# A change to a kernel

A Trainium2 kernel in Tile. Each change is traced through the code before it is run; then its result is given, and at the end why.

## The inputs

From the reference program:

~~~python
D_MODEL = 1024
BATCH = 1
SEQ = 512
DEPTH = 2
DEC_BATCH = 8
DEC_SEQ = 1
PAST_LEN = 4096
PAGE_SIZE = 128
EXPAND = 2
D_A = D_MODEL
D_B = D_MODEL
D_AB = D_A + D_B
CONV_A_WIDTH = 31
CONV_B_WIDTH = 3
D_C = EXPAND * D_MODEL
N_C_HEADS = 8
C_HEAD_DIM = D_C // N_C_HEADS
CHUNK = 128
N_EVEN = (DEPTH + 1) // 2
N_ODD = DEPTH // 2
AB_SPLITS = (D_A, 2 * D_A, 2 * D_A + D_B, 2 * D_A + 2 * D_B, 2 * D_A + 3 * D_B)
AB_IN = 2 * D_A + 3 * D_B + D_AB
C_IN = 3 * D_C
DEEPNORM_ALPHA = (2 * DEPTH) ** 0.25
DEEPNORM_BETA = (8 * DEPTH) ** -0.25
LN_EPS = 1e-5
kernel_name = "hybrid_conformer_shortconv_chunkgmlp_decode_step"
_drawn_inputs = setup_inputs
def setup_inputs(seed: int = 0) -> dict:
    key = jax.random.key(seed)
    ks = jax.random.split(key, 20)
    f32 = jnp.float32
    nrm = lambda k, shape, s: jax.random.normal(k, shape, f32) * s
    return {
        "x_prompt": nrm(ks[0], (BATCH, SEQ, D_MODEL), 1.0),
        "x_sample": nrm(ks[1], (DEC_BATCH, DEC_SEQ, D_MODEL), 1.0),
        "cache_conv_a": nrm(ks[2], (N_EVEN, DEC_BATCH, CONV_A_WIDTH - 1, D_A), 0.5),
        "cache_conv_b": nrm(ks[3], (N_EVEN, DEC_BATCH, CONV_B_WIDTH - 1, D_B), 1.0),
        "w_in_ab": nrm(ks[4], (N_EVEN, D_MODEL, AB_IN), D_MODEL ** -0.5),
        "conv_a_w": nrm(ks[5], (N_EVEN, CONV_A_WIDTH, D_A), CONV_A_WIDTH ** -0.5),
        "conv_a_b": nrm(ks[6], (N_EVEN, D_A), 0.02),
        "norm_a_g": 1.0 + nrm(ks[7], (N_EVEN, D_A), 0.05),
        "norm_a_b": nrm(ks[8], (N_EVEN, D_A), 0.02),
        "conv_b_w": nrm(ks[9], (N_EVEN, CONV_B_WIDTH, D_B), CONV_B_WIDTH ** -0.5),
        "w_out_ab": nrm(ks[10], (N_EVEN, D_AB, D_MODEL), DEEPNORM_BETA * D_AB ** -0.5),
        "w_in_c": nrm(ks[11], (N_ODD, D_MODEL, C_IN), D_MODEL ** -0.5),
        "w_s_c": nrm(ks[12], (N_ODD, N_C_HEADS, CHUNK, CHUNK), CHUNK ** -0.5),
        "b_s_c": 1.0 + nrm(ks[13], (N_ODD, N_C_HEADS, CHUNK), 0.1),
        "norm_v_g": 1.0 + nrm(ks[14], (N_ODD, D_C), 0.05),
        "norm_v_b": nrm(ks[15], (N_ODD, D_C), 0.02),
        "w_out_c": nrm(ks[16], (N_ODD, D_C, D_MODEL), DEEPNORM_BETA * D_C ** -0.5),
        "ln_g": 1.0 + nrm(ks[17], (DEPTH, D_MODEL), 0.05),
        "ln_b": nrm(ks[18], (DEPTH, D_MODEL), 0.02),
    }
def setup_inputs(seed=0):
    import zlib
    import numpy as np
    out = dict(_drawn_inputs(seed))
    spreads = {}
    factors = {'conv_a_b': 8.0, 'norm_a_g': 8.0, 'norm_a_b': 31.193, 'b_s_c': 3.692, 'norm_v_b': 2.752}
    for name, (base, spread) in spreads.items():
        noise = np.random.default_rng([zlib.crc32(name.encode()), seed]).standard_normal(out[name].shape)
        drawn = base * np.exp(spread * noise) if base else spread * noise
        out[name] = __import__('jax').numpy.asarray(drawn.astype(out[name].dtype))
    for name, factor in factors.items():
        out[name] = (out[name] * factor).astype(out[name].dtype)
    return out
~~~

## The kernel

This version passes the check below.

~~~python
import math
from contextlib import ExitStack
import concourse.bass as bass
import concourse.tile as tile
from concourse import mybir
from concourse._compat import with_exitstack
from concourse.masks import make_identity
F32 = mybir.dt.float32
F32R = mybir.dt.float32r
AF = mybir.ActivationFunctionType
ALU = mybir.AluOpType
AX = mybir.AxisListType
P = 128
D = 1024
E2 = 2048
SEQ = 512
NS = 8
T = SEQ + NS
TH = T // 2
KT = 8
WA = 31
WB = 3
PADA = WA - 1
PADB = WB - 1
NH = 8
NC = 4
ALPHA = 4.0 ** 0.25
EPS = 1e-5
PA_W = 0
PA_B = 31
PA_G = 32
PA_BB = 33
PB_W = 34
LN0_G, LN0_B, LN1_G, LN1_B = 37, 38, 39, 40
NPA = 41
LEAD = 5
@with_exitstack
def decoder_kernel(
    ctx: ExitStack,
    tc: tile.TileContext,
    xT: bass.AP,
    wu: bass.AP,
    cache_a: bass.AP,
    cache_b: bass.AP,
    pa_in: bass.AP,
    pv_in: bass.AP,
    wsT_in: bass.AP,
    bs_in: bass.AP,
    ws00_in: bass.AP,
    y_out: bass.AP,
    cap_out: bass.AP,
    cas_out: bass.AP,
    cbp_out: bass.AP,
    cbs_out: bass.AP,
    vs_out: bass.AP,
):
    nc = tc.nc
    const = ctx.enter_context(tc.tile_pool(name="const", bufs=1))
    slots = ctx.enter_context(tc.tile_pool(name="slots", bufs=1))
    wpool = ctx.enter_context(tc.tile_pool(name="wpool", bufs=1))
    tpool = ctx.enter_context(tc.tile_pool(name="tpool", bufs=1))
    tiny = ctx.enter_context(tc.tile_pool(name="tiny", bufs=1))
    zps = ctx.enter_context(tc.tile_pool(name="zps", bufs=3, space=bass.MemoryType.PSUM))
    mps = ctx.enter_context(tc.tile_pool(name="mps", bufs=2, space=bass.MemoryType.PSUM))
    def xs_slot(dt, name):
        return slots.tile([P, T], dt, tag="X", name=name, bufs=16)
    def y_slot(dt, name, n=T):
        return slots.tile([P, n], dt, tag="Y", name=name, bufs=17)
    def ab_slot(name):
        return slots.tile([P, T], F32, tag="AB", name=name, bufs=16)
    def tmp(name):
        return tpool.tile([P, T], F32, tag="T", name=name, bufs=9)
    def zt(name):
        return zps.tile([P, 2, 512], F32, tag="z", name=name)
    def mt(name):
        return mps.tile([P, 512], F32, tag="m", name=name)
    def zh(z):
        return z[:, :, :TH]
    def two(t):
        return t.rearrange("p (a b) -> p a b", a=2)
    def hs(h):
        return slice(h * TH, (h + 1) * TH)
    xh, xl = [], []
    for k in range(KT):
        x = tmp(f"x_{k}")
        nc.sync.dma_start(x, xT[:, k, :])
        h = xs_slot(F32R, f"xh_{k}")
        nc.scalar.copy(h, x)
        lo = xs_slot(F32R, f"xl_{k}")
        nc.vector.tensor_tensor(lo, x, h.bitcast(F32), op=ALU.subtract)
        xh.append(h)
        xl.append(lo)
    n_units = wu.shape[0]
    units = []
    def load_unit(wtag=("W", 12)):
        n = len(units)
        raw = wpool.tile([P, KT, P], F32, tag="raw", name=f"raw_{n}", bufs=3)
        nc.sync.dma_start(raw, wu[n])
        hi = wpool.tile([P, KT, P], F32R, tag=wtag[0], name=f"whi_{n}", bufs=wtag[1])
        nc.scalar.copy(hi, raw)
        lo = wpool.tile([P, KT, P], F32R, tag=wtag[0], name=f"wlo_{n}", bufs=wtag[1])
        nc.vector.tensor_tensor(lo, raw, hi.bitcast(F32), op=ALU.subtract)
        units.append((hi, lo))
    EXTRA = set()
    for base in (64, 128):
        EXTRA.update((base + 6, base + 7))
    def unit(n):
        while len(units) < min(n + 1 + LEAD, n_units):
            load_unit(("M", 4) if len(units) in EXTRA else ("W", 12))
        return units[n]
    def mm(ps, w, ah, al, h):
        hi, lo = w
        for k in range(KT):
            for j, (a, b) in enumerate(((hi, ah), (lo, ah), (hi, al))):
                nc.tensor.matmul(
                    ps,
                    a[:, k, :],
                    b[k][:, hs(h)],
                    start=(k == 0 and j == 0),
                    stop=(k == KT - 1 and j == 2),
                )
    def mm2(z, w, ah, al):
        hi, lo = w
        for k in range(KT):
            for h in range(2):
                for j, (a, b) in enumerate(((hi, ah), (lo, ah), (hi, al))):
                    nc.tensor.matmul(
                        z[:, h, :TH],
                        a[:, k, :],
                        b[k][:, hs(h)],
                        start=(k == 0 and j == 0),
                        stop=(k == KT - 1 and j == 2),
                    )
    unit(0)
    pa = const.tile([P, KT, NPA], F32, name="pa")
    nc.gpsimd.dma_start(pa, pa_in)
    pv = const.tile([P, 2 * KT, 2], F32, name="pv")
    nc.gpsimd.dma_start(pv, pv_in)
    ws00 = const.tile([P, NH], F32, name="ws00")
    nc.gpsimd.dma_start(ws00, ws00_in)
    ones_d = const.tile([P, P], F32, name="ones_d")
    nc.gpsimd.memset(ones_d, 1.0 / D)
    ident = const.tile([P, P], F32, name="ident")
    make_identity(nc, ident)
    eps = const.tile([P, 1], F32, name="eps")
    nc.gpsimd.memset(eps, EPS)
    neg_half = const.tile([P, NS], F32, name="neg_half")
    nc.gpsimd.memset(neg_half, -0.5)
    xs = []
    for j in range(2):
        t = wpool.tile([P, 4, NS, WA], F32, tag="M", name=f"xs_{j}", bufs=4)
        nc.gpsimd.dma_start(t, cache_a[:, 4 * j : 4 * j + 4])
        xs.append(t)
    xb = tiny.tile([P, KT, NS, WB], F32, name="xb")
    nc.gpsimd.dma_start(xb, cache_b)
    cA, sB = [], []
    apads, chs = [], []
    BG = 100000
    def background():
        return tc.high_priority(-BG)
    def conv_pair(pair):
        with background():
            for i in pair:
                nc.scalar.activation(
                    cA[i][:, :SEQ],
                    apads[i][:, 0:SEQ],
                    AF.Identity,
                    scale=pa[:, i, PA_W : PA_W + 1],
                    bias=pa[:, i, PA_B : PA_B + 1],
                )
            for j in range(1, WA):
                for i in pair:
                    nc.vector.scalar_tensor_tensor(
                        cA[i][:, :SEQ],
                        apads[i][:, j : j + SEQ],
                        pa[:, i, PA_W + j : PA_W + j + 1],
                        cA[i][:, :SEQ],
                        op0=ALU.mult,
                        op1=ALU.add,
                    )
    n = 0
    for i in range(KT):
        z = zt(f"z_gate{i}")
        mm2(z, unit(n), xh, xl)
        n += 1
        sg = tmp(f"sg_{i}")
        nc.scalar.activation(two(sg), zh(z), AF.Sigmoid)
        z = zt(f"z_val{i}")
        mm2(z, unit(n), xh, xl)
        n += 1
        ap = y_slot(F32, f"apad_{i}", PADA + T)
        apads.append(ap)
        nc.gpsimd.memset(ap[:, :PADA], 0.0)
        nc.vector.tensor_tensor(two(ap[:, PADA:]), zh(z), two(sg), op=ALU.mult)
        nc.gpsimd.tensor_copy(xs[i // 4][:, i % 4, :, PADA], ap[:, PADA + SEQ :])
        nc.gpsimd.dma_start(cap_out[:, i, :], ap[:, SEQ : SEQ + PADA])
        cA.append(ab_slot(f"cA_{i}"))
        if i % 2 == 1:
            conv_pair((i - 1, i))
        z = zt(f"z_c{i}")
        mm2(z, unit(n), xh, xl)
        n += 1
        c = tmp(f"c_{i}")
        nc.scalar.copy(two(c), zh(z))
        z = zt(f"z_h{i}")
        mm2(z, unit(n), xh, xl)
        n += 1
        ch = y_slot(F32, f"ch_{i}", PADB + T)
        chs.append(ch)
        nc.gpsimd.memset(ch[:, :PADB], 0.0)
        nc.vector.tensor_tensor(two(ch[:, PADB:]), zh(z), two(c), op=ALU.mult)
        nc.gpsimd.tensor_copy(xb[:, i, :, PADB], ch[:, PADB + SEQ :])
        nc.gpsimd.dma_start(cbp_out[:, i, :], ch[:, SEQ : SEQ + PADB])
        s = ab_slot(f"sB_{i}")
        sB.append(s)
        nc.scalar.mul(s[:, :SEQ], ch[:, 0:SEQ], pa[:, i, PB_W : PB_W + 1])
        for j in range(1, WB):
            nc.vector.scalar_tensor_tensor(
                s[:, :SEQ],
                ch[:, j : j + SEQ],
                pa[:, i, PB_W + j : PB_W + j + 1],
                s[:, :SEQ],
                op0=ALU.mult,
                op1=ALU.add,
            )
    nc.gpsimd.dma_start(cbs_out, xb)
    prodb = tmp("prodb")[:, : KT * NS * WB].rearrange("p (a b c) -> p a b c", a=KT, b=NS)
    nc.vector.tensor_tensor(
        prodb,
        xb,
        pa[:, :, None, PB_W : PB_W + WB].to_broadcast([P, KT, NS, WB]),
        op=ALU.mult,
    )
    sbs = tiny.tile([P, KT, NS], F32, name="sbs")
    nc.vector.tensor_reduce(sbs, prodb, axis=AX.X, op=ALU.add)
    for i in range(KT):
        nc.gpsimd.tensor_copy(sB[i][:, SEQ:], sbs[:, i, :])
    with background():
        for j in range(2):
            nc.gpsimd.dma_start(cas_out[:, 4 * j : 4 * j + 4], xs[j])
            proda = wpool.tile([P, 4, NS, WA], F32, tag="M", name=f"proda_{j}", bufs=4)
            nc.vector.tensor_tensor(
                proda,
                xs[j],
                pa[:, 4 * j : 4 * j + 4, None, PA_W : PA_W + WA].to_broadcast([P, 4, NS, WA]),
                op=ALU.mult,
            )
            cas = tiny.tile([P, 4, NS], F32, name=f"cas_{j}")
            nc.vector.tensor_reduce(cas, proda, axis=AX.X, op=ALU.add)
            for i in range(4 * j, 4 * j + 4):
                nc.scalar.activation(
                    cA[i][:, SEQ:], cas[:, i - 4 * j, :], AF.Identity, bias=pa[:, i, PA_B : PA_B + 1]
                )
    def col_stats(dst, src, func, bias=0.0):
        for h in range(2):
            m = mt("st")
            nc.tensor.matmul(m[:, :TH], ones_d, src[:, hs(h)], start=True, stop=True)
            nc.scalar.activation(dst[:, hs(h)], m[:, :TH], func, bias=bias)
    with background():
        tot = tmp("tot_a")
        nc.vector.tensor_tensor(tot, cA[0], cA[1], op=ALU.add)
        for i in range(2, KT):
            nc.vector.tensor_tensor(tot, tot, cA[i], op=ALU.add)
        mean = tmp("mean_a")
        col_stats(mean, tot, AF.Copy)
        ssq = None
        for i in range(KT):
            nc.vector.tensor_tensor(cA[i], cA[i], mean, op=ALU.subtract)
            sq = tmp(f"sq_a{i}")
            nc.scalar.activation(sq, cA[i], AF.Square)
            if ssq is None:
                ssq = sq
            else:
                nc.vector.tensor_tensor(ssq, ssq, sq, op=ALU.add)
        rstd = tmp("rstd_a")
        col_stats(rstd, ssq, AF.Sqrt, bias=eps)
        nc.vector.reciprocal(rstd, rstd)
        for i in range(KT):
            nc.vector.tensor_tensor(cA[i], cA[i], rstd, op=ALU.mult)
            nc.scalar.activation(
                cA[i],
                cA[i],
                AF.Silu,
                scale=pa[:, i, PA_G : PA_G + 1],
                bias=pa[:, i, PA_BB : PA_BB + 1],
            )
    for i in range(KT):
        z = zt(f"z_post{i}")
        mm2(z, unit(n), xh, xl)
        n += 1
        nc.vector.tensor_tensor(two(sB[i]), zh(z), two(sB[i]), op=ALU.mult)
    def gated(br, tag):
        nonlocal n
        yh, yl = [], []
        for i in range(KT):
            z = zt(f"z_g{tag}{i}")
            mm2(z, unit(n), xh, xl)
            n += 1
            g = tmp(f"silu_{tag}{i}")
            nc.scalar.activation(two(g), zh(z), AF.Silu)
            nc.vector.tensor_tensor(g, g, br[i], op=ALU.mult)
            h = y_slot(F32R, f"yh_{tag}{i}")
            nc.scalar.copy(h, g)
            lo = y_slot(F32R, f"yl_{tag}{i}")
            nc.vector.tensor_tensor(lo, g, h.bitcast(F32), op=ALU.subtract)
            yh.append(h)
            yl.append(lo)
        return yh, yl
    yh, yl = gated(sB, "b")
    res = []
    for d in range(KT):
        xr = tmp(f"xr_{d}")
        nc.sync.dma_start(xr, xT[:, d, :])
        z = zt(f"z_o{d}")
        mm2(z, unit(n), yh, yl)
        n += 1
        r = ab_slot(f"r_{d}")
        nc.vector.scalar_tensor_tensor(two(r), two(xr), ALPHA, zh(z), op0=ALU.mult, op1=ALU.add)
        res.append(r)
    yh, yl = gated(cA, "a")
    def out_half(base, h, yh, yl, res, lnc, done):
        c = hs(h)
        tot = tpool.tile([P, TH], F32, tag="S", name=f"tot_{base}_{h}", bufs=4)
        for d in range(KT):
            z = zt(f"z_p{base}_{h}_{d}")
            mm(z[:, 0, :TH], unit(base + d), yh, yl, h)
            nc.vector.tensor_tensor(res[d][:, c], z[:, 0, :TH], res[d][:, c], op=ALU.add)
            if d == 1:
                nc.vector.tensor_tensor(tot, res[0][:, c], res[1][:, c], op=ALU.add)
            elif d > 1:
                nc.vector.tensor_tensor(tot, tot, res[d][:, c], op=ALU.add)
        def norm():
            m = mt(f"mean_{base}_{h}")
            nc.tensor.matmul(m[:, :TH], ones_d, tot, start=True, stop=True)
            ssq = None
            for d in range(KT):
                nc.vector.tensor_tensor(res[d][:, c], res[d][:, c], m[:, :TH], op=ALU.subtract)
                sq = tpool.tile([P, TH], F32, tag="S", name=f"sq_{base}_{h}_{d}", bufs=4)
                nc.scalar.activation(sq, res[d][:, c], AF.Square)
                if ssq is None:
                    ssq = sq
                else:
                    nc.vector.tensor_tensor(ssq, ssq, sq, op=ALU.add)
            m = mt(f"var_{base}_{h}")
            nc.tensor.matmul(m[:, :TH], ones_d, ssq, start=True, stop=True)
            rstd = tpool.tile([P, TH], F32, tag="S", name=f"rstd_{base}_{h}", bufs=4)
            nc.scalar.activation(rstd, m[:, :TH], AF.Sqrt, bias=eps)
            nc.vector.reciprocal(rstd, rstd)
            for d in range(KT):
                nc.vector.tensor_tensor(res[d][:, c], res[d][:, c], rstd, op=ALU.mult)
                nc.scalar.activation(
                    res[d][:, c],
                    res[d][:, c],
                    AF.Identity,
                    scale=pa[:, d, lnc : lnc + 1],
                    bias=pa[:, d, lnc + 1 : lnc + 2],
                )
                done(d, h)
        return norm
    x1h = [None] * KT
    x1l = [None] * KT
    def split_x1(d, h):
        c = hs(h)
        if h == 0:
            x1h[d] = xs_slot(F32R, f"x1h_{d}")
            x1l[d] = xs_slot(F32R, f"x1l_{d}")
        nc.scalar.copy(x1h[d][:, c], res[d][:, c])
        nc.vector.tensor_tensor(
            x1l[d][:, c], res[d][:, c], x1h[d][:, c].bitcast(F32), op=ALU.subtract
        )
    out_half(n, 0, yh, yl, res, LN0_G, split_x1)()
    out_half(n, 1, yh, yl, res, LN0_G, split_x1)()
    n += KT
    wt = wpool.tile([P, NH, P], F32, tag="M", name="wt", bufs=4)
    nc.gpsimd.dma_start(wt, wsT_in)
    bs = wpool.tile([P, NH, P], F32, tag="M", name="bs", bufs=4)
    nc.gpsimd.dma_start(bs, bs_in)
    nc.gpsimd.affine_select(
        wt, wt, pattern=[[0, NH], [1, P]], compare_op=ALU.is_ge, fill=0.0, base=0, channel_multiplier=-1
    )
    NV = 2 * KT
    NVF = 6
    vt = [None] * NV
    vtok = [None] * NV
    vs = tiny.tile([P, NV, NS], F32, name="vs")
    stats = tiny.tile([P, NC, NV, 6], F32, name="stats")
    def v_evac(i, ps, h):
        nc.scalar.activation(vt[i][:, hs(h)], ps, AF.Gelu_apprx_tanh)
    def v_tok(i):
        nc.gpsimd.tensor_copy(vs[:, i, :], vt[i][:, SEQ:])
        m = mt(f"vt_{i}")
        for c in range(NC):
            nc.tensor.transpose(m[:, c * P : (c + 1) * P], vt[i][:, c * P : (c + 1) * P], ident)
        t = ab_slot(f"vtok_{i}")
        nc.scalar.copy(t[:, :SEQ], m)
        for c in range(NC):
            nc.vector.bn_stats(stats[:, c, i, :], t[:, c * P : (c + 1) * P])
        vtok[i] = t
    for i in range(0, NVF, 2):
        z = zt(f"z_v{i}_0")
        for j in range(2):
            mm(z[:, j, :TH], unit(n + i + j), x1h, x1l, 0)
            vt[i + j] = y_slot(F32, f"v_{i + j}")
            v_evac(i + j, z[:, j, :TH], 0)
    for i in range(0, NVF, 2):
        z = zt(f"z_v{i}_1")
        for j in range(2):
            mm(z[:, j, :TH], unit(n + i + j), x1h, x1l, 1)
            v_evac(i + j, z[:, j, :TH], 1)
            if i + j > 0:
                v_tok(i + j - 1)
    for i in range(NVF, NV):
        z = zt(f"z_v{i}")
        mm2(z, unit(n + i), x1h, x1l)
        vt[i] = y_slot(F32, f"v_{i}")
        nc.scalar.activation(two(vt[i]), zh(z), AF.Gelu_apprx_tanh)
        v_tok(i - 1)
    n += NV
    mix = [None] * NV
    def u_units(g0):
        nonlocal n
        gu = []
        for i in range(g0, g0 + 4):
            z = zt(f"z_u{i}")
            mm2(z, unit(n), x1h, x1l)
            n += 1
            t = tmp(f"gu_{i}")
            nc.scalar.activation(two(t), zh(z), AF.Gelu_apprx_tanh)
            gu.append(t)
            if i == 0:
                v_finish()
        return gu
    mv = tiny.tile([P, NC, 2], F32, name="mv")
    rs = tiny.tile([P, NC], F32, name="rs")
    mixs = tiny.tile([P, NV, NS], F32, name="mixs")
    rowsum = wpool.tile([P, NH, P], F32, tag="M", name="rowsum", bufs=4)
    def v_finish():
        v_tok(NV - 1)
        for c in range(NC):
            nc.vector.bn_aggr(mv[:, c, :], stats[:, c, :, :].rearrange("p a b -> p (a b)"))
        nc.vector.tensor_scalar_add(rs, mv[:, :, 1], EPS)
        nc.gpsimd.tensor_tensor(rs, rs, neg_half[:, :NC], op=ALU.pow)
        for i in range(NV):
            for c in range(NC):
                nc.vector.tensor_scalar(
                    vtok[i][:, c * P : (c + 1) * P],
                    vtok[i][:, c * P : (c + 1) * P],
                    mv[:, c, 0:1],
                    rs[:, c : c + 1],
                    op0=ALU.subtract,
                    op1=ALU.mult,
                )
        for j in range(2):
            m = mt(f"rows_{j}")
            nc.tensor.matmul(
                m, ones_d, wt[:, 4 * j : 4 * j + 4, :].rearrange("p a b -> p (a b)"), start=True, stop=True
            )
            nc.scalar.mul(
                rowsum[:, 4 * j : 4 * j + 4, :].rearrange("p a b -> p (a b)"), m, float(D)
            )
        ssum = tiny.tile([P, NS], F32, name="ssum")
        nc.vector.tensor_reduce(ssum, vs.rearrange("p a b -> p b a"), axis=AX.X, op=ALU.add)
        m = mt("vs_mean")
        nc.tensor.matmul(m[:, :NS], ones_d, ssum, start=True, stop=True)
        smean = tiny.tile([P, NS], F32, name="smean")
        nc.vector.tensor_scalar_mul(smean, m[:, :NS], 0.5)
        bc = lambda t: t[:, None, :].to_broadcast([P, NV, NS])
        nc.vector.tensor_tensor(vs, vs, bc(smean), op=ALU.subtract)
        vq = tmp("vq")[:, : NV * NS].rearrange("p (a b) -> p a b", a=NV)
        nc.vector.tensor_tensor(vq, vs, vs, op=ALU.mult)
        qsum = tiny.tile([P, NS], F32, name="qsum")
        nc.vector.tensor_reduce(qsum, vq.rearrange("p a b -> p b a"), axis=AX.X, op=ALU.add)
        m = mt("vs_var")
        nc.tensor.matmul(m[:, :NS], ones_d, qsum, start=True, stop=True)
        srs = tiny.tile([P, NS], F32, name="srs")
        nc.vector.tensor_scalar(srs, m[:, :NS], 0.5, EPS, op0=ALU.mult, op1=ALU.add)
        nc.gpsimd.tensor_tensor(srs, srs, neg_half, op=ALU.pow)
        nc.vector.tensor_tensor(vs, vs, bc(srs), op=ALU.mult)
        pb = lambda j: pv[:, :, j : j + 1].to_broadcast([P, NV, NS])
        nc.vector.tensor_tensor(vs, vs, pb(0), op=ALU.mult)
        nc.vector.tensor_tensor(vs, vs, pb(1), op=ALU.add)
        nc.gpsimd.dma_start(vs_out, vs)
        four = lambda t: t.rearrange("p (a c) b -> p a c b", c=2)
        nc.vector.tensor_tensor(
            four(mixs), four(vs), ws00[:, :, None, None].to_broadcast([P, NH, 2, NS]), op=ALU.mult
        )
        nc.vector.tensor_tensor(
            four(mixs), four(mixs), bs[:, :, None, 0:1].to_broadcast([P, NH, 2, NS]), op=ALU.add
        )
    def mix_unit(i):
        h = i // 2
        cm = tpool.tile([P, P], F32, tag="cm", name=f"cm_{i}", bufs=2)
        nc.vector.scalar_tensor_tensor(
            cm, rowsum[:, h, :], pv[:, i, 1:2], bs[:, h, :], op0=ALU.mult, op1=ALU.add
        )
        m = mt(f"mix_{i}")
        for c in range(NC):
            nc.tensor.matmul(
                m[:, c * P : (c + 1) * P], vtok[i][:, c * P : (c + 1) * P], wt[:, h, :], start=True, stop=True
            )
        t = tmp(f"mix_{i}")
        nc.vector.scalar_tensor_tensor(
            t[:, :SEQ].rearrange("p (c t) -> p c t", c=NC),
            m.rearrange("p (c t) -> p c t", c=NC),
            pv[:, i, 0:1],
            cm[:, None, :].to_broadcast([P, NC, P]),
            op0=ALU.mult,
            op1=ALU.add,
        )
        nc.gpsimd.tensor_copy(t[:, SEQ:], mixs[:, i, :])
        mix[i] = t
    def c_group(g0):
        nonlocal n
        gu = u_units(g0)
        for i in range(g0, g0 + 4):
            mix_unit(i)
            nc.vector.tensor_tensor(mix[i], mix[i], gu[i - g0], op=ALU.mult)
        for i in range(g0, g0 + 4):
            z = zt(f"z_gc{i}")
            mm2(z, unit(n), x1h, x1l)
            n += 1
            g = tmp(f"silu_c{i}")
            nc.scalar.activation(two(g), zh(z), AF.Silu)
            nc.vector.tensor_tensor(g, g, mix[i], op=ALU.mult)
            h = y_slot(F32R, f"y1h_{i}")
            nc.scalar.copy(h, g)
            lo = y_slot(F32R, f"y1l_{i}")
            nc.vector.tensor_tensor(lo, g, h.bitcast(F32), op=ALU.subtract)
            yh.append(h)
            yl.append(lo)
    yh, yl = [], []
    c_group(0)
    c_group(4)
    res = []
    for d in range(KT):
        z = zt(f"z_q{d}")
        mm2(z, unit(n), yh, yl)
        n += 1
        r = ab_slot(f"r1_{d}")
        nc.vector.scalar_tensor_tensor(
            two(r), two(x1h[d].bitcast(F32)), ALPHA, zh(z), op0=ALU.mult, op1=ALU.add
        )
        nc.vector.scalar_tensor_tensor(
            r, x1l[d].bitcast(F32), ALPHA, r, op0=ALU.mult, op1=ALU.add
        )
        res.append(r)
    yh, yl = [], []
    c_group(8)
    c_group(12)
    def store(d, h):
        nc.sync.dma_start(y_out[:, d, hs(h)], res[d][:, hs(h)])
    out_half(n, 0, yh, yl, res, LN1_G, store)()
    out_half(n, 1, yh, yl, res, LN1_G, store)()
def _units(w, e0, e1):
    w = w[:, e0:e1]
    n = (e1 - e0) // P
    return w.reshape(KT, P, n, P).transpose(2, 1, 0, 3)
def _chan(a, n):
    a = a.reshape(a.shape[:-1] + (n, P))
    k = a.ndim
    return a.transpose((k - 1, k - 2) + tuple(range(k - 2)))
def kernel(**inputs):
    import numpy as np
    import concourse.bacc as bacc
    from concourse.bass_utils import run_bass_kernel_spmd
    a = {k: np.asarray(v) for k, v in inputs.items()}
    x = np.concatenate([a["x_prompt"][0], a["x_sample"][:, 0]], axis=0)
    xT = _chan(x, KT)
    wab, woab = a["w_in_ab"][0], a["w_out_ab"][0]
    wc, woc = a["w_in_c"][0], a["w_out_c"][0]
    val, gate = _units(wab, 0, D), _units(wab, D, 2 * D)
    post, pre = _units(wab, 2 * D, 3 * D), _units(wab, 3 * D, 4 * D)
    hh, ga, gb = _units(wab, 4 * D, 5 * D), _units(wab, 5 * D, 6 * D), _units(wab, 6 * D, 7 * D)
    first = np.stack([gate, val, pre, hh], axis=1).reshape(4 * KT, P, KT, P)
    u, v, g = _units(wc, 0, E2), _units(wc, E2, 2 * E2), _units(wc, 2 * E2, 3 * E2)
    parts = [first, post, gb, _units(woab[D:], 0, D), ga, _units(woab[:D], 0, D), v]
    for half in range(2):
        for q in range(2):
            s = slice(8 * half + 4 * q, 8 * half + 4 * q + 4)
            parts += [u[s], g[s]]
        parts.append(_units(woc[half * D : (half + 1) * D], 0, D))
    wu = np.concatenate(parts, axis=0)
    ca = _chan(a["cache_conv_a"][0], KT)
    ca = np.concatenate([ca, np.zeros(ca.shape[:3] + (1,), ca.dtype)], axis=3)
    cb = _chan(a["cache_conv_b"][0], KT)
    cb = np.concatenate([cb, np.zeros(cb.shape[:3] + (1,), cb.dtype)], axis=3)
    pa = np.concatenate(
        [
            a["conv_a_w"][0],
            a["conv_a_b"],
            a["norm_a_g"],
            a["norm_a_b"],
            a["conv_b_w"][0],
            a["ln_g"][0:1],
            a["ln_b"][0:1],
            a["ln_g"][1:2],
            a["ln_b"][1:2],
        ],
        axis=0,
    )
    pa = _chan(pa, KT)
    pv = _chan(np.concatenate([a["norm_v_g"], a["norm_v_b"]], axis=0), 2 * KT)
    wsT = a["w_s_c"][0].transpose(2, 0, 1)
    bs = np.broadcast_to(a["b_s_c"][0][None], (P, NH, P))
    ws00 = np.broadcast_to(a["w_s_c"][0][:, 0, 0][None], (P, NH))
    ins = {
        "xT": xT, "wu": wu, "cache_a": ca, "cache_b": cb, "pa": pa, "pv": pv,
        "wsT": wsT, "bs": bs, "ws00": ws00,
    }
    outs = {
        "y": (P, KT, T),
        "cap": (P, KT, PADA),
        "cas": (P, KT, NS, WA),
        "cbp": (P, KT, PADB),
        "cbs": (P, KT, NS, WB),
        "vs": (P, 2 * KT, NS),
    }
    nc = bacc.Bacc("TRN2", target_bir_lowering=False, num_devices=1)
    arrays, args = {}, []
    for name, arr in ins.items():
        arr = np.ascontiguousarray(arr)
        arrays[f"in_{name}"] = arr
        args.append(nc.dram_tensor(f"in_{name}", arr.shape, F32, kind="ExternalInput").ap())
    for name, shape in outs.items():
        args.append(nc.dram_tensor(f"out_{name}", shape, F32, kind="ExternalOutput").ap())
    with tile.TileContext(nc) as tc:
        decoder_kernel(tc, *args)
    r = run_bass_kernel_spmd(nc, [arrays], core_ids=[0]).results[0]
    y = r["out_y"].transpose(2, 1, 0).reshape(T, D)
    back = lambda t, w: t.transpose(2, 3, 1, 0).reshape(NS, w, D)
    return (
        y[None, :SEQ],
        y[SEQ:, None, :],
        r["out_cap"].transpose(2, 1, 0).reshape(1, 1, PADA, D),
        back(r["out_cas"], WA)[None, :, 1:],
        r["out_cbp"].transpose(2, 1, 0).reshape(1, 1, PADB, D),
        back(r["out_cbs"], WB)[None, :, 1:],
        r["out_vs"].transpose(2, 1, 0).reshape(1, NS, 1, E2),
    )
~~~

## The check

Each version is built for the chip and then run in the instruction-level simulator with its race detector on. The run must end, and the outputs must be finite and agree with the reference within bounds. A version can fail by a data race, a semaphore race, a deadlock, NaN or inf, wrong values, a read of memory that it has not written, or a refusal by the build. The simulator fills memory that was never written with NaN and refuses most reads of bytes that still belong to an earlier tile. Tile gives a tile its slot at its first write; tiles of one tag take their slots in the order in which the code first writes them, while other ready work may be reordered; a deadlock over slots is found when the kernel is built.

## Change 1, to the kernel above

~~~diff
--- before.py
+++ after.py
@@ -60,16 +60,19 @@
     wpool = ctx.enter_context(tc.tile_pool(name="wpool", bufs=1))
     tpool = ctx.enter_context(tc.tile_pool(name="tpool", bufs=1))
     tiny = ctx.enter_context(tc.tile_pool(name="tiny", bufs=1))
-    zps = ctx.enter_context(tc.tile_pool(name="zps", bufs=3, space=bass.MemoryType.PSUM))
+    cps = ctx.enter_context(tc.tile_pool(name="cps", bufs=2, space=bass.MemoryType.PSUM))
+    zps = ctx.enter_context(tc.tile_pool(name="zps", bufs=2, space=bass.MemoryType.PSUM))
     mps = ctx.enter_context(tc.tile_pool(name="mps", bufs=2, space=bass.MemoryType.PSUM))
     def xs_slot(dt, name):
         return slots.tile([P, T], dt, tag="X", name=name, bufs=16)
     def y_slot(dt, name, n=T):
         return slots.tile([P, n], dt, tag="Y", name=name, bufs=17)
     def ab_slot(name):
-        return slots.tile([P, T], F32, tag="AB", name=name, bufs=16)
+        return slots.tile([P, T], F32, tag="AB", name=name, bufs=8)
     def tmp(name):
-        return tpool.tile([P, T], F32, tag="T", name=name, bufs=9)
+        return tpool.tile([P, T], F32, tag="T", name=name, bufs=7)
+    def btmp(name):
+        return tpool.tile([P, T], F32, tag="B", name=name, bufs=4)
     def zt(name):
         return zps.tile([P, 2, 512], F32, tag="z", name=name)
     def mt(name):
@@ -99,8 +102,10 @@
         hi = wpool.tile([P, KT, P], F32R, tag=wtag[0], name=f"whi_{n}", bufs=wtag[1])
         nc.scalar.copy(hi, raw)
         lo = wpool.tile([P, KT, P], F32R, tag=wtag[0], name=f"wlo_{n}", bufs=wtag[1])
-        nc.vector.tensor_tensor(lo, raw, hi.bitcast(F32), op=ALU.subtract)
+        eng = nc.gpsimd if n in ON_POOL else nc.vector
+        eng.tensor_tensor(lo, raw, hi.bitcast(F32), op=ALU.subtract)
         units.append((hi, lo))
+    ON_POOL = set(range(2, 46))
     EXTRA = set()
     for base in (64, 128):
         EXTRA.update((base + 6, base + 7))
@@ -160,24 +165,24 @@
         return tc.high_priority(-BG)
     def conv_pair(pair):
         with background():
+            acc = {}
             for i in pair:
-                nc.scalar.activation(
-                    cA[i][:, :SEQ],
-                    apads[i][:, 0:SEQ],
-                    AF.Identity,
-                    scale=pa[:, i, PA_W : PA_W + 1],
-                    bias=pa[:, i, PA_B : PA_B + 1],
-                )
+                acc[i] = cps.tile([P, SEQ], F32, tag="cv", name=f"acc_{i}")
+                nc.scalar.mul(acc[i], apads[i][:, 0:SEQ], pa[:, i, PA_W : PA_W + 1])
             for j in range(1, WA):
                 for i in pair:
                     nc.vector.scalar_tensor_tensor(
-                        cA[i][:, :SEQ],
+                        acc[i],
                         apads[i][:, j : j + SEQ],
                         pa[:, i, PA_W + j : PA_W + j + 1],
-                        cA[i][:, :SEQ],
+                        acc[i],
                         op0=ALU.mult,
                         op1=ALU.add,
                     )
+            for i in pair:
+                nc.scalar.activation(
+                    cA[i][:, :SEQ], acc[i], AF.Identity, bias=pa[:, i, PA_B : PA_B + 1]
+                )
     n = 0
     for i in range(KT):
         z = zt(f"z_gate{i}")
@@ -211,7 +216,7 @@
         nc.vector.tensor_tensor(two(ch[:, PADB:]), zh(z), two(c), op=ALU.mult)
         nc.gpsimd.tensor_copy(xb[:, i, :, PADB], ch[:, PADB + SEQ :])
         nc.gpsimd.dma_start(cbp_out[:, i, :], ch[:, SEQ : SEQ + PADB])
-        s = ab_slot(f"sB_{i}")
+        s = slots.tile([P, T], F32, tag="SB", name=f"sB_{i}", bufs=8)
         sB.append(s)
         nc.scalar.mul(s[:, :SEQ], ch[:, 0:SEQ], pa[:, i, PB_W : PB_W + 1])
         for j in range(1, WB):
@@ -224,7 +229,7 @@
                 op1=ALU.add,
             )
     nc.gpsimd.dma_start(cbs_out, xb)
-    prodb = tmp("prodb")[:, : KT * NS * WB].rearrange("p (a b c) -> p a b c", a=KT, b=NS)
+    prodb = btmp("prodb")[:, : KT * NS * WB].rearrange("p (a b c) -> p a b c", a=KT, b=NS)
     nc.vector.tensor_tensor(
         prodb,
         xb,
@@ -256,34 +261,6 @@
             m = mt("st")
             nc.tensor.matmul(m[:, :TH], ones_d, src[:, hs(h)], start=True, stop=True)
             nc.scalar.activation(dst[:, hs(h)], m[:, :TH], func, bias=bias)
-    with background():
-        tot = tmp("tot_a")
-        nc.vector.tensor_tensor(tot, cA[0], cA[1], op=ALU.add)
-        for i in range(2, KT):
-            nc.vector.tensor_tensor(tot, tot, cA[i], op=ALU.add)
-        mean = tmp("mean_a")
-        col_stats(mean, tot, AF.Copy)
-        ssq = None
-        for i in range(KT):
-            nc.vector.tensor_tensor(cA[i], cA[i], mean, op=ALU.subtract)
-            sq = tmp(f"sq_a{i}")
-            nc.scalar.activation(sq, cA[i], AF.Square)
-            if ssq is None:
-                ssq = sq
-            else:
-                nc.vector.tensor_tensor(ssq, ssq, sq, op=ALU.add)
-        rstd = tmp("rstd_a")
-        col_stats(rstd, ssq, AF.Sqrt, bias=eps)
-        nc.vector.reciprocal(rstd, rstd)
-        for i in range(KT):
-            nc.vector.tensor_tensor(cA[i], cA[i], rstd, op=ALU.mult)
-            nc.scalar.activation(
-                cA[i],
-                cA[i],
-                AF.Silu,
-                scale=pa[:, i, PA_G : PA_G + 1],
-                bias=pa[:, i, PA_BB : PA_BB + 1],
-            )
     for i in range(KT):
         z = zt(f"z_post{i}")
         mm2(z, unit(n), xh, xl)
@@ -306,7 +283,36 @@
             yh.append(h)
             yl.append(lo)
         return yh, yl
+    def norm_a():
+        ssq = None
+        tot = btmp("tot_a")
+        nc.vector.tensor_tensor(tot, cA[0], cA[1], op=ALU.add)
+        for i in range(2, KT):
+            nc.vector.tensor_tensor(tot, tot, cA[i], op=ALU.add)
+        mean = btmp("mean_a")
+        col_stats(mean, tot, AF.Copy)
+        for i in range(KT):
+            nc.vector.tensor_tensor(cA[i], cA[i], mean, op=ALU.subtract)
+            sq = btmp(f"sq_a{i}")
+            nc.scalar.activation(sq, cA[i], AF.Square)
+            if ssq is None:
+                ssq = sq
+            else:
+                nc.vector.tensor_tensor(ssq, ssq, sq, op=ALU.add)
+        rstd = btmp("rstd_a")
+        col_stats(rstd, ssq, AF.Sqrt, bias=eps)
+        nc.vector.reciprocal(rstd, rstd)
+        for i in range(KT):
+            nc.vector.tensor_tensor(cA[i], cA[i], rstd, op=ALU.mult)
+            nc.scalar.activation(
+                cA[i],
+                cA[i],
+                AF.Silu,
+                scale=pa[:, i, PA_G : PA_G + 1],
+                bias=pa[:, i, PA_BB : PA_BB + 1],
+            )
     yh, yl = gated(sB, "b")
+    norm_a()
     res = []
     for d in range(KT):
         xr = tmp(f"xr_{d}")
@@ -314,13 +320,13 @@
         z = zt(f"z_o{d}")
         mm2(z, unit(n), yh, yl)
         n += 1
-        r = ab_slot(f"r_{d}")
+        r = slots.tile([P, T], F32, tag="SB", name=f"r_{d}", bufs=8)
         nc.vector.scalar_tensor_tensor(two(r), two(xr), ALPHA, zh(z), op0=ALU.mult, op1=ALU.add)
         res.append(r)
     yh, yl = gated(cA, "a")
     def out_half(base, h, yh, yl, res, lnc, done):
         c = hs(h)
-        tot = tpool.tile([P, TH], F32, tag="S", name=f"tot_{base}_{h}", bufs=4)
+        tot = btmp(f"tot_{base}_{h}")[:, :TH]
         for d in range(KT):
             z = zt(f"z_p{base}_{h}_{d}")
             mm(z[:, 0, :TH], unit(base + d), yh, yl, h)
@@ -335,7 +341,7 @@
             ssq = None
             for d in range(KT):
                 nc.vector.tensor_tensor(res[d][:, c], res[d][:, c], m[:, :TH], op=ALU.subtract)
-                sq = tpool.tile([P, TH], F32, tag="S", name=f"sq_{base}_{h}_{d}", bufs=4)
+                sq = btmp(f"sq_{base}_{h}_{d}")[:, :TH]
                 nc.scalar.activation(sq, res[d][:, c], AF.Square)
                 if ssq is None:
                     ssq = sq
@@ -343,7 +349,7 @@
                     nc.vector.tensor_tensor(ssq, ssq, sq, op=ALU.add)
             m = mt(f"var_{base}_{h}")
             nc.tensor.matmul(m[:, :TH], ones_d, ssq, start=True, stop=True)
-            rstd = tpool.tile([P, TH], F32, tag="S", name=f"rstd_{base}_{h}", bufs=4)
+            rstd = btmp(f"rstd_{base}_{h}")[:, :TH]
             nc.scalar.activation(rstd, m[:, :TH], AF.Sqrt, bias=eps)
             nc.vector.reciprocal(rstd, rstd)
             for d in range(KT):
@@ -391,7 +397,7 @@
         m = mt(f"vt_{i}")
         for c in range(NC):
             nc.tensor.transpose(m[:, c * P : (c + 1) * P], vt[i][:, c * P : (c + 1) * P], ident)
-        t = ab_slot(f"vtok_{i}")
+        t = ab_slot(f"vtok_{i}") if i < 8 else slots.tile([P, T], F32, tag="SB", name=f"vtok_{i}", bufs=8)
         nc.scalar.copy(t[:, :SEQ], m)
         for c in range(NC):
             nc.vector.bn_stats(stats[:, c, i, :], t[:, c * P : (c + 1) * P])
@@ -466,7 +472,7 @@
         nc.vector.tensor_scalar_mul(smean, m[:, :NS], 0.5)
         bc = lambda t: t[:, None, :].to_broadcast([P, NV, NS])
         nc.vector.tensor_tensor(vs, vs, bc(smean), op=ALU.subtract)
-        vq = tmp("vq")[:, : NV * NS].rearrange("p (a b) -> p a b", a=NV)
+        vq = btmp("vq")[:, : NV * NS].rearrange("p (a b) -> p a b", a=NV)
         nc.vector.tensor_tensor(vq, vs, vs, op=ALU.mult)
         qsum = tiny.tile([P, NS], F32, name="qsum")
         nc.vector.tensor_reduce(qsum, vq.rearrange("p a b -> p b a"), axis=AX.X, op=ALU.add)
@@ -623,7 +629,7 @@
         args.append(nc.dram_tensor(f"in_{name}", arr.shape, F32, kind="ExternalInput").ap())
     for name, shape in outs.items():
         args.append(nc.dram_tensor(f"out_{name}", shape, F32, kind="ExternalOutput").ap())
-    with tile.TileContext(nc) as tc:
+    with tile.TileContext(nc, schedule_with_timeline_sim=True) as tc:
         decoder_kernel(tc, *args)
     r = run_bass_kernel_spmd(nc, [arrays], core_ids=[0]).results[0]
     y = r["out_y"].transpose(2, 1, 0).reshape(T, D)
~~~

### Trace

1. Hunks, in diff order:
 - Pools: `cps` (bufs=2, PSUM) is new and `zps` goes from 3 to 2. `AB` goes from 16 to 8, `T` from 9 to 7, and `btmp` adds tag `B` with 4 buffers.
 - `load_unit`: `lo` of units 2..45 is computed on GpSimd.
 - `conv_pair`: the accumulator moves from `cA[i]` to PSUM tile `acc[i]`, and the bias is added at the end.
 - `sB_i`: new tag `SB`, bufs=8.
 - `prodb`: tag `T` to `B`.
 - The background norm block is removed and returns as `norm_a()`, called after `gated(sB, "b")` at normal priority, on `B`.
 - `r_d`: tag `SB`.
 - `out_half`: `tot`, `sq`, `rstd` move from `S` to `[:, :TH]` views of `B`.
 - `vtok_i`: `AB` for i<8, else `SB`.
 - `vq`: tag `B`.
 - `TileContext(nc, schedule_with_timeline_sim=True)`.

2. PSUM space. `acc` is [128, 512] F32, 2048 bytes, one bank: 2 × 1 = 2. `z` is 2 × 512 × 4 = 4096 bytes, two banks: 2 × 2 = 4. `m` is 2 × 1 = 2. The total is 8 of 8 banks, against 3·2 + 2 = 8 before. It fits.

3. SBUF space. Pieces of one size trade places. `AB` 16 × 2080 becomes `AB` 8 + `SB` 8, each × 2080: no difference. `T` 9 × 2080 + `S` 4 × 1040 = 18720 + 4160 = 22880. Now `T` 7 × 2080 + `B` 4 × 2080 = 14560 + 8320 = 22880. Is any `S` tile left? Its three creators, `tot`, `sq` and `rstd`, are all replaced. The footprint is no larger than what the passing version used, so the large total (`W` 49152, `Y` 17 × about 2200, and so on) does not grow.

4. Convolution operands. `nc.scalar.mul(acc[i], apads[i][:, 0:SEQ], pa[...])` is ScalarE writing 4-byte elements into PSUM, which is legal. The `scalar_tensor_tensor` takes `apads` from SBUF, a [P,1] scalar from SBUF and `acc[i]` from PSUM, so it has a single PSUM tensor input. The Trainium skill's PSUM page says a second one would read as zeros; there is none here. All operands start at partition 0.

5. Convolution values. Trip j=0 writes all 512 columns, j=1 reads columns 1..512 of the pad, and j=30 reads 30..541 of 550. The final `activation` with bias writes `cA[i][:, :SEQ]`. Bias is added once, last instead of first: a rounding-level difference. Do the two accumulators share a bank? `acc_0` and `acc_1` are separate one-bank tiles, and Tile orders ScalarE and VectorE accesses within each.

6. Slots of `cv`. Pair (0,1) takes both. `acc_2` waits for the activation reading `acc_0`, which needs only `cA_0`; `AB` holds 8 and nothing else is in it yet. No cycle.

7. Bytes of `cA`. Columns 0..511 come from `conv_pair`, and 512..519 from the `cas` activations at the end of the background block. `norm_a` reads full width and stands later in the code than both, so the tracked dependencies make it wait in spite of its higher priority. No unwritten bytes.

8. Names. `ON_POOL` is assigned before `unit(0)` first runs `load_unit`. `col_stats`, `eps` and `cA` exist before `norm_a()`, and `ssq` is local and set to None inside it. `btmp` is defined at the top.

9. GpSimd subtraction. `raw`, `hi.bitcast(F32)` and `lo` are all SBUF, so the PSUM prohibition does not apply. Each core works on its own 16 partitions, with ScalarE's `hi` as a cross-engine input that Tile guards. Whether GpSimd may produce F32R is not printed; VectorE already writes that type, and the skill states no engine difference here. Port sharing with VectorE costs time only.

10. Tag `z` with two slots. Each `mm2` holds one tile until its evacuation. In the early v loop one `z` serves units i and i+1 and is then evacuated by `v_evac`. In `u_units`, `z_u0` is read before `v_finish()` is called. At most one tile is needed for progress, so two suffice.

11. Tag `T` with seven. `x_0..x_7` are each freed by their subtraction, so `x_7` gets `x_0`'s slot. In `c_group`, four `gu` plus `mix_0` make 5, then each `gu` frees as its mix is multiplied; four mixes plus one `silu_c` make 5 again. `silu_a0` may sit waiting for `norm_a`, but `norm_a` uses only `B` and `m`.

12. Tag `B` with four. `prodb` is freed by its reduce. `tot_a`, `mean_a`, `sq_a0` (kept as `ssq`) and `sq_a1` make four; `sq_a2` takes `tot_a`'s slot, since `col_stats` has read it. `rstd_a` follows once `ssq` can be read, with the last squares already gone. In `out_half`: `tot`, `ssq`, one or two squares, `rstd`. A previous half's `rstd` is released by its own multiplications, which need no new `B` tile. `vq` needs 128 of 520 columns. No circular wait.

13. Tag `SB`. Order is `sB_0..7`, `r_0..7`, `vtok_8..15`. `r_0` needs `sB_0` free, whose last reader is the multiply in `gated` b trip 0. `vtok_8` needs an `r` free, whose last reader is `split_x1(d, 1)`; that lies before every v unit. Later `res = []` rebinds to `r1`, so no late reader of `r` exists.

14. Tag `AB`. Order is `cA_0..7`, `vtok_0..7`, `r1_0..7`. `cA_7` ends in `gated` a. `r1_0` wants `vtok_0`, last read by `mix_unit(0)` in `c_group(0)`; `r1_7` wants `vtok_7`, read in `c_group(4)`. Both groups precede the `r1` loop. `c_group(8)` and `c_group(12)` read `vtok_8..15`, in `SB`, untouched by `r1`. This is exactly the split at i<8.

15. Tag `Y`, 17 slots: 8 `apad` and 8 `ch` leave one. `gated` b needs 16, so it waits for background convolutions. Those need only `cv`, `AB` and VectorE/ScalarE time. The norm no longer stands ahead of them. Tag `M` is unchanged: `xs_0`, `xs_1`, `proda_0`, `proda_1`, then units 70 and 71 once the background reductions are done.

16. Tag `m`: `st` tiles are read at once by `activation`. In `out_half`, the mean tile and the variance tile make two, which fits.

17. The scheduler flag: its handling is not printed. It appears to select how ready work is ordered; dependencies still hold, and steps 6 and 10–16 do not rely on a particular ordering.

18. Forecast. No fault is found. The riskiest new accesses are `vtok_8..15` and `r1_d` in halved tags; they are closed by `ab_slot(...) if i < 8 else` together with `c_group(0)`, `c_group(4)` standing before `r1_d`. Residual risk lies in the unseen flag and the GpSimd F32R output. A pass is expected.

Verdict before the run: it passes the check (chance of passing: 87 in 100).

### Result

The version passed the check.

## Why change 1 passed

A near version deadlocked:

~~~text
DeadlockException: Deadlock detected!
Tile r_0_3458 (needed by I-3459, InstTensorScalarPtr from kernel.py::321) is waiting for a slot of tag 'AB' of pool 'slots' (bufs=8); all of that tag's slots are held by cA_0_297, cA_1_536, cA_2_841, cA_3_1080, cA_4_1385, cA_5_1624, cA_6_1929, cA_7_2168.
Tile z_o2_3521 (needed by I-3528, InstMatmult from kernel.py::130) is waiting for a slot of tag 'z' of pool 'zps' (bufs=2); all of that tag's slots are held by z_o0_3403, z_o1_3462.
[cut]
~~~

From that version to this one (the hunks that bear on the fault; 9 others are left out):

~~~diff
--- before.py
+++ after.py
@@ -318,5 +321,5 @@
         mm2(z, unit(n), yh, yl)
         n += 1
-        r = ab_slot(f"r_{d}")
+        r = slots.tile([P, T], F32, tag="SB", name=f"r_{d}", bufs=8)
         nc.vector.scalar_tensor_tensor(two(r), two(xr), ALPHA, zh(z), op0=ALU.mult, op1=ALU.add)
         res.append(r)
@@ -395,5 +398,5 @@
         for c in range(NC):
             nc.tensor.transpose(m[:, c * P : (c + 1) * P], vt[i][:, c * P : (c + 1) * P], ident)
-        t = ab_slot(f"vtok_{i}")
+        t = ab_slot(f"vtok_{i}") if i < 8 else slots.tile([P, T], F32, tag="SB", name=f"vtok_{i}", bufs=8)
         nc.scalar.copy(t[:, :SEQ], m)
         for c in range(NC):
~~~

The place where this could most easily have broken is `AB` after its cut from 16 to 8 buffers. `cA_0..7` fill all 8, and their last readers are in `gated(cA, "a")`, after the `r_d` loop.

The deciding rule, from the message and the stated Tile behaviour, is that a tile takes its slot at its first write and tiles of one tag are first written in code order. In the near version `r_0` also asked for `AB`. Its `scalar_tensor_tensor` is what empties `z_o0`, so `z_o0` and `z_o1` stayed held and `z_o2` waited. The `z` tiles of `gated(cA, "a")` stand behind them in tag `z`, so `cA` could never be released. The printed part of the message names `r_0`, the eight `cA` tiles and `z_o0` to `z_o2`; the place of the `z` tiles of `gated(cA, "a")` is read from the code.

Here `slots.tile([P, T], F32, tag="SB", name=f"r_{d}", bufs=8)` takes the slots of `sB_d`, last read by the earlier `gated(sB, "b")`. The original had 16 `AB` buffers, and `r_d` could reuse those of `sB`.

The `vtok` split covers the next point: 16 token tiles live together would not fit 8 `AB` slots. That failure by itself was not run. `r1_d` reuses `vtok_0..7` after `c_group(0)` and `c_group(4)`.

The trace in hindsight. The forecast was right. Steps 13 and 14 decided it: they order `sB`, `r_d`, `vtok` and `r1_d` within the two 8-buffer tags and find each slot's last reader ahead of the next claim. They do not spell out the cycle that `r_d` in `AB` would form.

Step 15 is false in "The norm no longer stands ahead of them". The removed norm block stood after every `conv_pair` call and read the `cA` tiles they write, so it never stood ahead of the convolutions. The slot conclusion for `Y` does not need it.

Step 9 left GpSimd writing F32R open, and step 17 guessed what `schedule_with_timeline_sim=True` does. The pass settles that the build and simulator accept both, and nothing about the chip.

To carry over. When a tag's buffers are cut and its tiles are divided between two tags, list for each tag the tiles in first-write order and check that the slot each one takes has its last reader before that write, including readers that themselves wait on PSUM tiles which the new write must empty.
